# A change to a kernel

A Trainium2 kernel in Tile for eight cores. Each change is traced through the code before it is run; then its result is given, and at the end why.

## The inputs

From the reference program:

~~~python
D_MODEL = 1024
BATCH = 1
SEQ = 256
DEPTH = 1
MIX_DIM = D_MODEL
HEAD_DIM = 64
ATTN_DIM = MIX_DIM // 2
N_ATTN_HEADS = ATTN_DIM // HEAD_DIM
POOL_DIM = MIX_DIM - ATTN_DIM
POOL_WINDOWS = (2, 4, 8, 16)
N_POOL_GROUPS = len(POOL_WINDOWS)
POOL_GROUP_DIM = POOL_DIM // N_POOL_GROUPS
Q_BLOCK = 128
IN_DIM = POOL_DIM + 3 * ATTN_DIM + N_ATTN_HEADS
N_EXPERT_GROUPS = 4
EXPERTS_PER_GROUP = 8
TOP_K = 2
D_EXPERT = D_MODEL // 2
PLE_DIM = 256
EPS = 1e-6
kernel_name = "hybrid_pool_fox_hmoe_ple"
_drawn_inputs = setup_float32
def setup_float32(seed: int = 0) -> dict:
    key = jax.random.key(0)
    ks = jax.random.split(key, 24)
    L, D, H = DEPTH, D_MODEL, N_ATTN_HEADS
    G, E, F = N_EXPERT_GROUPS, EXPERTS_PER_GROUP, D_EXPERT
    nrm = lambda k, shape, fan_in: jax.random.normal(k, shape, jnp.float32) * (fan_in ** -0.5)
    gain = lambda k, shape: 1.0 + 0.02 * jax.random.normal(k, shape, jnp.float32)
    return {
        "x": jax.random.normal(ks[0], (BATCH, SEQ, D), jnp.float32),
        "p": jax.random.normal(ks[1], (L, BATCH, SEQ, PLE_DIM), jnp.float32),
        "g_mix": gain(ks[2], (L, D)),
        "w_in": nrm(ks[3], (L, D, IN_DIM), D),
        "b_f": jnp.linspace(1.0, 4.0, H, dtype=jnp.float32)[None, :] + 0.1 * jax.random.normal(ks[4], (L, H), jnp.float32),
        "w_pool": nrm(ks[5], (L, N_POOL_GROUPS, POOL_GROUP_DIM, POOL_GROUP_DIM), POOL_GROUP_DIM),
        "s_pool": gain(ks[6], (L, POOL_DIM)),
        "w_out": nrm(ks[7], (L, MIX_DIM, D), MIX_DIM),
        "g_ffn": gain(ks[8], (L, D)),
        "w_grp": nrm(ks[9], (L, D, G), D),
        "b_grp": 0.01 * jax.random.normal(ks[10], (L, G), jnp.float32),
        "w_rt": nrm(ks[11], (L, D, G * E), D),
        "b_rt": 0.01 * jax.random.normal(ks[12], (L, G * E), jnp.float32),
        "w_e_gate": nrm(ks[13], (L, G, E, D, F), D),
        "w_e_up": nrm(ks[14], (L, G, E, D, F), D),
        "w_e_down": nrm(ks[15], (L, G, E, F, D), F),
        "g_ple": gain(ks[16], (L, D)),
        "w_ple_gate": nrm(ks[17], (L, D, D), D),
        "w_ple_proj": nrm(ks[18], (L, PLE_DIM, D), PLE_DIM),
        "g_final": gain(ks[19], (D,)),
    }
def setup_float32(seed=0):
    import zlib
    import numpy as np
    out = dict(_drawn_inputs(seed))
    spreads = {}
    factors = {'s_pool': 2.706,
     'b_grp': 8.0,
     'b_rt': 17.559,
     'g_ple': 64.0,
     'g_final': 8.009,
     'g_ffn': 3.869}
    for name, (base, spread) in spreads.items():
        noise = np.random.default_rng([zlib.crc32(name.encode()), seed]).standard_normal(out[name].shape)
        drawn = base * np.exp(spread * noise) if base else spread * noise
        out[name] = __import__('jax').numpy.asarray(drawn.astype(out[name].dtype))
    for name, factor in factors.items():
        out[name] = (out[name] * factor).astype(out[name].dtype)
    return out
def setup_inputs():
    return {k: jnp.asarray(v).astype(jnp.bfloat16) for k, v in setup_float32(0).items()}
~~~

## The kernel

This version passes the check below. Parts that the changes do not touch are left out, as marked.

~~~python
import numpy as np
import concourse.bass as bass
from concourse import mybir
BF = mybir.dt.bfloat16
F32 = mybir.dt.float32
ALU = mybir.AluOpType
ACT = mybir.ActivationFunctionType
AX = mybir.AxisListType
G = [list(range(8))]
D, S = 1024, 256
KD = 8
NE = 4
CAP = 32
EPS = 1e-6
NEG = -1e30
PAIR = ("core_a", "core_b")
ALL = ("core_a", "core_b", "hbm")
def input_shard_spec():
    return {
        "w_e_gate": (None, PAIR, "hbm", None, None),
        "w_e_up": (None, PAIR, "hbm", None, None),
        "w_e_down": (None, PAIR, "hbm", None, None),
        "w_pool": (None, PAIR, None, "hbm"),
        "s_pool": (None, ALL),
        "b_f": (None, ALL),
        "w_ple_gate": (None, None, ALL),
        "w_ple_proj": (None, None, ALL),
        "g_final": (ALL,),
    }
def place_tables():
    out = np.zeros((8, 128, S), np.float32)
    for c in range(8):
        for q in range(128):
            out[c, q, 128 * (q // 16 % 2) + 16 * c + q % 16] = 1.0
    return out
def kernel(tc, ins, outs):
    nc = tc.nc
    V, A, T, P, Q = nc.vector, nc.scalar, nc.tensor, nc.gpsimd, nc.sync
    wtab = nc.inline_tensor(np.repeat(np.array([2, 2, 4, 4, 8, 8, 16, 16], np.float32), 128).reshape(8, 128), name="window_table")
    places = nc.inline_tensor(place_tables().astype(mybir.dt.np(BF)), name="place_tables")
    pid = nc.sync.partition_id()
    with (
        tc.sbuf_pool(name="big", bufs=1) as big,
        tc.sbuf_pool(name="sb", bufs=1) as sb,
        tc.psum_pool(name="ps", bufs=1) as ps,
    ):
        def pa(shape, dt=F32, name="pa"):
            return ps.tile(shape, dt, tag="A", bufs=2, name=name)
        def pb(shape, dt=F32, name="pb"):
            return ps.tile(shape, dt, tag="B", bufs=2, name=name)
        def pc(shape, dt=F32, name="pc"):
            return ps.tile(shape, dt, tag="C", bufs=4, name=name)
        x0 = sb.tile([128, 2, D], BF, name="x0", tag="s1")
        xap = ins["x"][0]
        for a in range(2):
            Q.dma_start(out=x0[:, a, :], in_=xap[a * 128 : (a + 1) * 128, :])
        g8 = sb.tile([8, 128], BF, name="g8")
        A.dma_start(out=g8[:], in_=ins["g_mix"][0].rearrange("(k p) -> k p", p=128))
        g8f = sb.tile([8, 128], BF, name="g8f")
        A.dma_start(out=g8f[:], in_=ins["g_ffn"][0].rearrange("(k p) -> k p", p=128))
        wr_b = sb.tile([128, KD, 36], BF, name="wr_b")
        A.dma_start(out=wr_b[:, :, 4:36], in_=ins["w_rt"][0].rearrange("(k p) c -> p k c", p=128))
        win = big.tile([128, KD, 336], BF, name="win")
        wsrc = ins["w_in"][0].rearrange("(k p) c -> p k c", p=128)
        pg = nc.sync.snap(pid // 2)
        for i in range(2):
            Q.dma_start(out=win[:, :, 64 * i : 64 * i + 64], in_=wsrc[:, :, bass.ds(pid * 64 + 512 * (i + 1), 64)])
        Q.dma_start(out=win[:, :, 128:129], in_=wsrc[:, :, bass.ds(pid + 2048, 1)])
        bf_b = sb.tile([128, 1], BF, name="bf_b")
        Q.dma_start(out=bf_b[:], in_=ins["b_f"][0:1, :].broadcast_to([128, 1]))
        Q.dma_start(out=win[:, :, 144:272], in_=wsrc[:, :, bass.ds(pg * 128, 128)])
        Q.dma_start(out=win[:, :, 272:336], in_=wsrc[:, :, bass.ds(pid * 64 + 1536, 64)])
        win_w = sb.tile([128, 1], F32, name="win_w")
        Q.dma_start(out=win_w[:], in_=wtab[bass.ds(pid, 1), :].rearrange("o p -> p o"))
        wpool_b = sb.tile([128, 64], BF, name="wpool_b")
        Q.dma_start(out=wpool_b[:], in_=ins["w_pool"][0, 0])
        sp_b = sb.tile([64, 1], BF, name="sp_b")
        Q.dma_start(out=sp_b[:], in_=ins["s_pool"][0].rearrange("(p o) -> p o", o=1))
        wout = big.tile([128, D], BF, name="wout")
        Q.dma_start(out=wout[0:64, :], in_=ins["w_out"][0, bass.ds(pid * 64, 64), :])
        Q.dma_start(out=wout[64:128, :], in_=ins["w_out"][0, bass.ds(pid * 64 + 512, 64), :])
        big_dmas = []
        def load(out, in_):
            d = Q.dma_start(out=out, in_=in_)
            if len(big_dmas) >= 4:
                tc.add_manual_dep(d.ins, big_dmas[-4].ins.name,
                                  mybir.DependencyInfo(mybir.DependencyClass.Sync, mybir.DependencyReason.DATA),
                                  reason="pace the weight stream")
            big_dmas.append(d)
        g4 = sb.tile([4, 256], BF, name="g4")
        br_b = sb.tile([1, 36], BF, name="br_b")
        pin = sb.tile([128, 2, 256], BF, name="pin")
        g8p = sb.tile([8, 128], BF, name="g8p")
        gfin = sb.tile([128, 128], BF, name="gfin")
        place = sb.tile([128, S], BF, name="place")
        xo = sb.tile([32, D], BF, name="xo")
        small = [
            (wr_b[:, :, 0:4], ins["w_grp"][0].rearrange("(k p) c -> p k c", p=128)),
            (g4[:], ins["g_ffn"][0].rearrange("(j f) -> j f", j=4)),
            (xo[0:16, :], xap[bass.ds(pid * 16, 16), :]),
            (xo[16:32, :], xap[bass.ds(pid * 16 + 128, 16), :]),
            (br_b[:, 0:4], ins["b_grp"][0:1, :]),
            (br_b[:, 4:36], ins["b_rt"][0:1, :]),
            (g8p[:], ins["g_ple"][0].rearrange("(j q) -> j q", j=8)),
            (gfin[:], ins["g_final"].rearrange("(o q) -> o q", o=1).broadcast_to([128, 128])),
            (place[:], places[bass.ds(pid, 1), :, :].rearrange("o p t -> (o p) t")),
        ]
        wg = big.tile([128, NE, KD, 512], BF, name="wg")
        wu = big.tile([128, NE, KD, 512], BF, name="wu")
        wd = big.tile([128, NE, 4, D], BF, name="wd")
        for w, n in ((wg, "w_e_gate"), (wu, "w_e_up")):
            for h in range(4):
                for e in range(NE):
                    load(w[:, e, h * 2 : h * 2 + 2, :],
                         ins[n][0, 0, e].rearrange("(k p) f -> p k f", p=128)[:, h * 2 : h * 2 + 2, :])
                    if small:
                        o, i_ = small.pop(0)
                        Q.dma_start(out=o, in_=i_)
        for j in range(4):
            for e in range(NE):
                load(wd[:, e, :, j * 256 : (j + 1) * 256],
                     ins["w_e_down"][0, 0, e].rearrange("(k p) f -> p k f", p=128)[:, :, j * 256 : (j + 1) * 256])
        wpg = big.tile([128, 8, 128], BF, name="wpg")
        wpp = big.tile([128, 2, 128], BF, name="wpp")
        load(pin[:], ins["p"][0, 0].rearrange("(a p) f -> p a f", p=128))
        load(wpp[:], ins["w_ple_proj"][0].rearrange("(k p) q -> p k q", p=128))
        for j in range(8):
            Q.dma_start(out=wpg[16 * j : 16 * j + 16, :, :],
                        in_=ins["w_ple_gate"][0, 128 * j : 128 * j + 128, :].rearrange("(r i) q -> i r q", r=8))
        with tc.manual_schedule(engines={mybir.EngineType.PE, mybir.EngineType.Activation, mybir.EngineType.DVE}):
            diff = sb.tile([128, 128], F32, name="diff")
            P.iota(diff[:], pattern=[[1, 128]], base=0, channel_multiplier=-1, allow_small_or_imprecise_dtypes=True)
            half = sb.tile([128, 2], F32, name="half")
            P.memset(half[:], -0.5)
            uinc = sb.tile([128, 256], F32, name="uinc")
            P.memset(uinc[:, 128:256], 1.0)
            onesb = sb.tile([128, 128], BF, name="onesb")
            P.memset(onesb[:], 1.0)
            scv = sb.tile([128, 1], F32, name="scv")
            P.memset(scv[:], 1.0)
            e4a = sb.tile([4, 128], F32, name="e4a")
            P.iota(e4a[:], pattern=[[1, 128]], base=0, channel_multiplier=-32, allow_small_or_imprecise_dtypes=True)
            tpos = sb.tile([128, 128], F32, name="tpos")
            P.iota(tpos[:], pattern=[[1, 128]], base=1, channel_multiplier=0, allow_small_or_imprecise_dtypes=True)
            slot2 = sb.tile([128, 128], F32, name="slot2")
            P.iota(slot2[:], pattern=[[1, 128]], base=CAP - 1000, channel_multiplier=0, allow_small_or_imprecise_dtypes=True)
            slot = sb.tile([128, CAP], F32, name="slot")
            P.iota(slot[:], pattern=[[1, CAP]], base=-1000, channel_multiplier=0, allow_small_or_imprecise_dtypes=True)
            dblk = sb.tile([128, 128], F32, name="dblk")
            for b in range(4):
                P.iota(dblk[32 * b : 32 * b + 32, :], pattern=[[0, 4], [1, 32]], base=0, channel_multiplier=-1,
                       allow_small_or_imprecise_dtypes=True)
            lg = sb.tile([32, 8], F32, name="lg")
            P.memset(lg[:], NEG)
            key = sb.tile([32, 8], F32, name="key")
            P.memset(key[:], 3e38)
            key2 = sb.tile([32, 8], F32, name="key2")
            P.memset(key2[:], 3e38)
            idb = sb.tile([128, 128], BF, name="idb")
            V.tensor_scalar(idb[:], diff[:], 0.0, None, ALU.is_equal)
            id8 = sb.tile([128, 128], BF, name="id8")
            V.tensor_scalar(id8[:], diff[:], 0.0, 0.125, ALU.is_equal, ALU.mult)
            id32 = sb.tile([128, 128], F32, name="id32")
            V.tensor_scalar(id32[:], diff[:], 0.0, None, ALU.is_equal)
            V.tensor_scalar(uinc[:, 0:128], diff[:], 0.0, None, ALU.is_ge)
            ustr = sb.tile([128, 128], BF, name="ustr")
            V.tensor_scalar(ustr[:], diff[:], 0.0, None, ALU.is_gt)
            mneg = sb.tile([128, 128], BF, name="mneg")
            V.tensor_scalar(mneg[:], diff[:], 0.0, NEG, ALU.is_gt, ALU.mult)
            blk = sb.tile([128, 128], F32, name="blk")
            V.tensor_scalar(blk[:], dblk[:], 0.0, None, ALU.is_equal)
            wide = sb.tile([128, 240], BF, name="wide")
            P.memset(wide[:], 0.0)
            with nc.allow_low_precision("the sum of one-hot rows is exact"):
                V.tensor_reduce(wide[:, 112:128], idb[:].rearrange("p (r i) -> p i r", i=16), AX.X, ALU.add)
            e4b = sb.tile([4, 128], F32, name="e4b")
            V.tensor_scalar(e4b[:], e4a[:], 32.0, None, ALU.is_lt)
            e4 = sb.tile([4, 128], BF, name="e4")
            V.scalar_tensor_tensor(e4[:], e4a[:], 0.0, e4b[:], ALU.is_ge, ALU.mult)
            def rstd(src, n, name, mul=1.0):
                v_ = sb.tile([128, n], F32, name=name + "_v")
                V.tensor_scalar(v_[:], src, mul / D, EPS * mul, ALU.mult, ALU.add)
                r_ = sb.tile([128, n], F32, name=name + "_r")
                P.tensor_tensor(r_[:], v_[:], half[:, 0:n], ALU.pow)
                return r_
            def heat(n, pool=pa):
                warm = pool([128, 128], name="warm")
                for _ in range(n):
                    T.matmul(warm[:], idb[:], id8[:], start=True, stop=True)
            def heat4(n):
                warm = pc([128, 512], name="warm")
                for _ in range(n):
                    T.matmul(warm[:], idb[:], wout[:, 0:512], start=True, stop=True)
            heat(10, pb)
            gps = pa([128, 8], BF, "gps")
            T.transpose(gps[:], g8[:], idb[0:8, 0:8])
            gT = sb.tile([128, 8], F32, name="gT")
            V.tensor_copy(gT[:], gps[:])
            gpf = pa([128, 8], BF, "gpf")
            T.transpose(gpf[:], g8f[:], idb[0:8, 0:8])
            gfT = sb.tile([128, 8], F32, name="gfT")
            V.tensor_copy(gfT[:], gpf[:])
            gw = sb.tile([128, KD, 36], F32, name="gw")
            ghl = sb.tile([128, KD, 2, 36], BF, name="ghl")
            P.tensor_tensor(gw[:], wr_b[:], gfT[:].rearrange("p (k o) -> p k o", o=1).broadcast_to([128, KD, 36]), ALU.mult)
            P.tensor_copy(ghl[:, :, 0, :], gw[:])
            P.tensor_tensor(ghl[:, :, 1, :], gw[:], ghl[:, :, 0, :], ALU.subtract)
            ss0 = sb.tile([128, 2], F32, name="ss0")
            junk = sb.tile([128, D], BF, name="junk")
            xts = [pc([128, 2, 256], BF, "xt") for q in range(4)]
            for a in range(2):
                A.activation(junk[:], x0[:, a, :], ACT.Square, accum_out=ss0[:, a : a + 1])
                for k in range(KD):
                    T.transpose(xts[k // 2][:, k % 2, a * 128 : a * 128 + 128], x0[:, a, k * 128 : k * 128 + 128], idb[:])
            heat(6, pb)
            xh = sb.tile([128, KD, 256], BF, name="xh", tag="s3")
            xl = sb.tile([128, KD, 256], BF, name="xl", tag="s4")
            z = sb.tile([128, 2, 336], F32, name="z")
            zqs = [pa([128, 144], name="zq") for a in range(2)]
            korder = (0, 2, 4, 6, 1, 3, 5, 7)
            def zmm(zt, a, k, src, c0, c1):
                T.matmul(zt[:, 0 : c1 - c0], src[:, k, a * 128 : a * 128 + 128], win[:, k, c0:c1],
                         start=(src is xh and k == 0), stop=(src is xl and k == KD - 1))
            for i, k in enumerate(korder):
                xt = xts[k // 2][:, k % 2, :]
                A.activation(xh[:, k, :], xt, ACT.Copy, scale=gT[:, k : k + 1])
                V.scalar_tensor_tensor(xl[:, k, :], xt, gT[:, k : k + 1], xh[:, k, :], ALU.mult, ALU.subtract)
                if i == 1:
                    rs0 = rstd(ss0[:], 2, "n0")
            for i in range(KD + 1):
                for a in range(2):
                    if i < KD:
                        zmm(zqs[a], a, korder[i], xh, 0, 129)
                for a in range(2):
                    if i > 0:
                        zmm(zqs[a], a, korder[i - 1], xl, 0, 129)
            bf32 = sb.tile([128, 1], F32, name="bf32")
# ... lines 238 to 247 left out
            fl = sb.tile([128, 2], F32, name="fl")
            V.tensor_scalar(fl[:], z[:, :, 128], bf32[:], None, ALU.add)
            nab = sb.tile([128, 2], F32, name="nab")
            V.scalar_tensor_tensor(nab[:], fl[:], -1.0, fl[:], ALU.mult, ALU.min)
            A.activation(nab[:], nab[:], ACT.Softplus)
            qT = sb.tile([64, 256], F32, name="qT")
            kT = sb.tile([64, 256], F32, name="kT")
            A.mul(qT[:], qk[:, 0, :], 0.125)
            V.tensor_copy(kT[:], qk[:, 1, :])
            nlf = sb.tile([128, 2], F32, name="nlf")
            V.scalar_tensor_tensor(nlf[:], fl[:], 0.0, nab[:], ALU.min, ALU.subtract)
            nlb = sb.tile([128, 2, 128], F32, name="nlb")
# ... lines 260 to 263 left out
            mx = sb.tile([128, 2], F32, name="mx")
            sm = sb.tile([128, 2], F32, name="sm")
            rsm = sb.tile([128, 2], F32, name="rsm")
            pr = sb.tile([128, 2, 256], F32, name="pr", tag="s5")
            prn = sb.tile([128, 2, 256], F32, name="prn", tag="s6")
            sps = [pa([128, 256], name="sp") for a in range(2)]
            def scores(a):
                n = 128 * (a + 1)
                sp = sps[a]
                T.matmul(sp[:, 0:n], qT[:, a * 128 : a * 128 + 128], kT[:, 0:n], start=True, stop=False)
                T.matmul(sp[:, 0:n], nlb[:, 0, :], uinc[:, 0:n], start=False, stop=False)
                if a == 1:
                    T.matmul(sp[:, 128:256], nlb[:, 1, :], uinc[:, 0:128], start=False, stop=False)
                T.matmul(sp[:, n - 128 : n], idb[:], mneg[:], start=False, stop=True)
            def soft(a):
                n = 128 * (a + 1)
                V.tensor_reduce(mx[:, a : a + 1], sps[a][:, 0:n], AX.X, ALU.max, negate=True)
                A.activation(pr[:, a, 0:n], sps[a][:, 0:n], ACT.Exp, bias=mx[:, a : a + 1], accum_out=sm[:, a : a + 1])
            def norm(a):
                n = 128 * (a + 1)
                V.reciprocal(rsm[:, a : a + 1], sm[:, a : a + 1])
                V.tensor_scalar(prn[:, a, 0:n], pr[:, a, 0:n], rsm[:, a : a + 1], None, ALU.mult)
# ... lines 286 to 288 left out
            mtab = sb.tile([128, 3, 128], F32, name="mtab")
            band = sb.tile([128, 2, 128], F32, name="band")
            rcnt = sb.tile([128, 128], F32, name="rcnt")
            rwin = sb.tile([128, 1], F32, name="rwin")
            V.tensor_scalar(band[:, 0, :], diff[:], win_w[:], None, ALU.is_lt)
            V.tensor_scalar(band[:, 1, :], diff[:], 128.0, win_w[:], ALU.add, ALU.is_lt)
            V.tensor_scalar(rcnt[:], tpos[:], win_w[:], None, ALU.min)
            V.reciprocal(rcnt[:], rcnt[:])
# ... lines 297 to 309 left out
            norm(1)
            wpool = sb.tile([128, 64], F32, name="wpool")
            V.tensor_copy(wpool[:], wpool_b[:])
            V.tensor_copy(scv[0:64, :], sp_b[:])
            wop = pa([128, KD, 128], BF, "wop")
            for k in range(KD):
                T.transpose(wop[:, k, :], wout[:, k * 128 : k * 128 + 128], idb[:])
            woT = sb.tile([128, KD, 128], BF, name="woT")
            A.copy(woT[:], wop[:])
            ops = []
            for a in range(2):
                for h in range(2):
                    op = pc([128, 512], name="op")
                    T.matmul(op[:], id8[:], x0[:, a, 512 * h : 512 * h + 512], start=True, stop=False)
                    ops.append(op)
            dp = pb([128, 256], name="dp")
            T.matmul(dp[:, 0:128], z[:, 0, 144:272], mtab[:, 0, :], start=True, stop=True)
            T.matmul(dp[:, 128:256], z[:, 0, 144:272], mtab[:, 1, :], start=True, stop=False)
            pt = pa([128, 3, 128], name="pt")
            T.transpose(pt[:, 0, :], prn[:, 0, 0:128], id32[:])
            T.matmul(dp[:, 128:256], z[:, 1, 144:272], mtab[:, 2, :], start=False, stop=True)
            dT = sb.tile([128, 256], F32, name="dT")
            V.tensor_copy(dT[:], dp[:])
            T.transpose(pt[:, 1, :], prn[:, 1, 0:128], id32[:])
            T.transpose(pt[:, 2, :], prn[:, 1, 128:256], id32[:])
            Mp = pa([128, 2, 36], name="Mp")
            for k in range(KD):
                T.matmul(Mp[:], woT[:, k, :], ghl[:, k, :, :], start=(k == 0), stop=(k == KD - 1))
            prT = sb.tile([128, 3, 128], F32, name="prT")
            A.copy(prT[:], pt[:])
            mxs = [pb([128, 128], name="mixp") for a in range(2)]
            for a in range(2):
                T.matmul(mxs[a][0:64, :], wpool[:], dT[:, a * 128 : a * 128 + 128], start=True, stop=True)
# ... lines 343 to 345 left out
            M0 = sb.tile([128, 36], F32, name="M0")
            V.tensor_copy(M0[:], Mp[:, 0, :])
            M1 = sb.tile([128, 36], F32, name="M1")
            V.tensor_tensor(M1[:], M0[:], Mp[:, 1, :], ALU.add)
            Mh = sb.tile([128, 36], BF, name="Mh")
            V.tensor_copy(Mh[:], M1[:])
            Ml = sb.tile([128, 36], BF, name="Ml")
            V.tensor_tensor(Ml[:], M1[:], Mh[:], ALU.subtract)
            mh = sb.tile([128, 256], BF, name="mh")
            ml = sb.tile([128, 256], BF, name="ml")
            for a in range(2):
                c = slice(a * 128, a * 128 + 128)
                A.activation(mh[:, c], mxs[a][:], ACT.Copy, scale=scv[:])
                V.scalar_tensor_tensor(ml[:, c], mxs[a][:], scv[:], mh[:, c], ALU.mult, ALU.subtract)
            parts = [sb.tile([128, D], BF, name="part%d" % a, tag="s2%d" % a) for a in range(2)]
            for a in range(2):
                for h in range(2):
                    T.matmul(ops[2 * a + h][:], mh[:, a * 128 : a * 128 + 128], wout[:, 512 * h : 512 * h + 512], start=False, stop=True)
                A.copy(parts[a][:, 0:512], ops[2 * a][:])
                V.tensor_copy(parts[a][:, 512:1024], ops[2 * a + 1][:])
            plp = pa([128, 2, 36], name="plp")
            for a in range(2):
                c = slice(a * 128, a * 128 + 128)
# ... lines 369 to 371 left out
            pl = sb.tile([128, 2, 36], F32, name="pl")
            A.copy(pl[:], plp[:])
            recs = [sb.tile([128, 4, 256], BF, name="rec%d" % a, tag="r%d" % a) for a in range(2)]
            plr = sb.tile([32, 9, 36], F32, name="plr")
            with tc.collective(replica_groups=G, shared_outs=[recs[0][:], recs[1][:], plr[:, 0:8, :]], sems=3) as cc:
                incs = [cc.remote_dma_broadcast_einops(recs[a][:].rearrange("p j f -> p (j f)"), parts[a][:], remote_sem=cc.sems[a],
                                                       rearrange="R (S p) f -> S (R p) f") for a in range(2)]
                i2 = cc.remote_dma_broadcast_einops(plr[:, 0:8, :], pl[:], remote_sem=cc.sems[2], rearrange="R (S p) a e -> S (a p) R e")
                for a in range(2):
                    cc.wait_inc(cc.sems[a], incs[a], acquire=[recs[a][:]])
                cc.wait_inc(cc.sems[2], i2, acquire=[plr[:, 0:8, :]])
            xop = pb([128, KD, 32], BF, "xop")
            for k in range(KD):
                T.transpose(xop[:, k, :], xo[:, k * 128 : k * 128 + 128], idb[0:32, 0:32])
            xoT = sb.tile([128, KD, 32], BF, name="xoT")
            V.tensor_copy(xoT[:], xop[:])
            xlp = pb([32, 36], name="xlp")
            for k in range(KD):
                for i in range(2):
                    T.matmul(xlp[:], xoT[:, k, :], ghl[:, k, i, :], start=(k == 0 and i == 0), stop=(k == KD - 1 and i == 1))
            A.copy(plr[:, 8, :], xlp[:])
            heat4(0)
            gain = sb.tile([128, 256], F32, name="gain")
            gps2 = pb([128, 256], name="gps2")
            T.matmul(gps2[:], e4[:], g4[:], start=True, stop=True)
            A.copy(gain[:], gps2[:])
            gpl = sb.tile([128, 1], F32, name="gpl")
            gqp = pb([128, 8], BF, "gqp")
            T.transpose(gqp[:], g8p[:], idb[0:8, 0:8])
            ownp = pa([128, 16], BF, "ownp")
            T.transpose(ownp[:], place[0:16, 0:128], idb[0:16, 0:16])
            gq = sb.tile([128, 8], F32, name="gq")
            V.tensor_copy(gq[:], gqp[:])
            gx = sb.tile([128, 8, 16], F32, name="gx")
            V.tensor_tensor(gx[:], ownp[:].rearrange("p (o i) -> p o i", o=1).broadcast_to([128, 8, 16]),
                            gq[:].rearrange("p (j o) -> p j o", o=1).broadcast_to([128, 8, 16]), ALU.mult)
            glp = pa([128, 1], name="glp")
            T.matmul(glp[:], gx[:].rearrange("p j i -> p (j i)"), uinc[:, 255:256], start=True, stop=True)
            V.tensor_scalar(gpl[:], glp[:], 16.0, None, ALU.mult)
            brp = pb([32, 36], name="brp")
            T.matmul(brp[:], onesb[0:1, 0:32], br_b[:], start=True, stop=True)
            br = sb.tile([32, 36], F32, name="br")
            V.tensor_copy(br[:], brp[:])
            lsum = sb.tile([32, 36], F32, name="lsum")
            V.tensor_reduce(lsum[:], plr[:].rearrange("p r e -> p e r"), AX.X, ALU.add)
            h1a = pa([128, 256], name="h1a")
            h1b = pb([128, 256], name="h1b")
            for a in range(2):
                for dst in (h1b, h1a):
# ... lines 421 to 424 left out
            s1 = sb.tile([128, 1], F32, name="s1_")
# ... lines 426 to 428 left out
            hg = sb.tile([128, 256], F32, name="hg")
            V.tensor_tensor(hg[:], h1a[:], gain[:], ALU.mult)
            rs1 = rstd(ssb[:], 1, "n1")
            m1b = sb.tile([128, 256], BF, name="m1b")
            A.activation(m1b[:], hg[:], ACT.Copy, scale=rs1[:])
            le = sb.tile([32, 32], F32, name="le")
            V.scalar_tensor_tensor(lg[:, 0:4], lsum[:, 0:4], rs1[0:32, :], br[:, 0:4], ALU.mult, ALU.add)
            V.scalar_tensor_tensor(le[:], lsum[:, 4:36], rs1[0:32, :], br[:, 4:36], ALU.mult, ALU.add)
            top = sb.tile([32, 8], F32, name="top")
            V.max(top[:], lg[:])
            V.tensor_copy(key[:, 0:1], top[:, 0:1])
            lgr = sb.tile([32, 8], F32, name="lgr")
            V.match_replace(lgr[:], key[:], lg[:], -3e38)
            pen = sb.tile([32, 4], F32, name="pen")
            V.tensor_scalar(pen[:], lgr[:, 0:4], -2e38, NEG, ALU.is_gt, ALU.mult)
            ngm = sb.tile([32, 1], F32, name="ngm")
            V.tensor_scalar(ngm[:], top[:, 0:1], -1.0, None, ALU.mult)
            ge = sb.tile([32, 4], F32, name="ge")
            gs = sb.tile([32, 1], F32, name="gs")
            A.activation(ge[:], lg[:, 0:4], ACT.Exp, bias=ngm[:], accum_out=gs[:])
            lm = sb.tile([32, 4, 8], F32, name="lm")
# ... lines 450 to 452 left out
            top2 = sb.tile([32, 8], F32, name="top2")
            V.max(top2[:], lmf)
            V.tensor_copy(key2[:, 0:2], top2[:, 0:2])
            lmr = sb.tile([32, 32], F32, name="lmr")
            V.match_replace(lmr[:], key2[:], lmf, -3e38)
            selm = sb.tile([32, 32], F32, name="selm")
            V.tensor_scalar(selm[:], lmr[:], -2e38, None, ALU.is_lt)
            nv1 = sb.tile([32, 1], F32, name="nv1")
            V.tensor_scalar(nv1[:], top2[:, 0:1], -1.0, None, ALU.mult)
            ee = sb.tile([32, 32], F32, name="ee")
            A.activation(ee[:], lmf, ACT.Exp, bias=nv1[:])
            e2 = sb.tile([32, 1], F32, name="e2")
            A.activation(e2[:], top2[:, 1:2], ACT.Exp, bias=nv1[:])
            den = sb.tile([32, 1], F32, name="den")
            V.scalar_tensor_tensor(den[:], e2[:], 1.0, gs[:], ALU.add, ALU.mult)
            rden = sb.tile([32, 1], F32, name="rden")
            V.reciprocal(rden[:], den[:])
            comb = sb.tile([32, 32], F32, name="comb")
            V.scalar_tensor_tensor(comb[:], ee[:], rden[:], selm[:], ALU.mult, ALU.mult)
            h1h = sb.tile([128, 256], BF, name="h1h")
            h1l = sb.tile([128, 256], BF, name="h1l")
            A.copy(h1h[:], h1b[:])
            V.tensor_tensor(h1l[:], h1a[:], h1h[:], ALU.subtract)
            mn = sb.tile([128, 8, 256], BF, name="mn", tag="s4")
            cb = sb.tile([128, 2, NE], F32, name="cb")
# ... lines 478 to 482 left out
            mask = sb.tile([128, 2, NE], BF, name="mask")
            V.tensor_scalar(mask[:], cb[:], 0.0, None, ALU.is_gt)
            base = [sb.tile([128, 2, 2, 256], F32, name="base%d" % h, tag="s2%d" % h) for h in range(2)]
# ... lines 486 to 502 left out
            pos = sb.tile([128, 2 * NE], F32, name="pos")
            V.scalar_tensor_tensor(pos[:], mask[:].rearrange("p a e -> p (a e)"), -1000.0,
                                   posp[:].rearrange("p a e -> p (a e)"), ALU.mult, ALU.add)
            sel = sb.tile([128, 2, 128], BF, name="sel")
# ... lines 507 to 510 left out
            cnt = sb.tile([1, 1], mybir.dt.int32, name="cnt")
            V.tensor_reduce(cnt[:], cntp[:], AX.X, ALU.max)
            pw = sb.tile([128, 2, 128], BF, name="pw")
# ... lines 514 to 518 left out
            xg = sb.tile([128, KD, 128], BF, name="xg", tag="s3")
# ... lines 520 to 533 left out
            pwT = sb.tile([128, 2, 128], BF, name="pwT")
# ... lines 535 to 538 left out
            with tc.If(most > CAP, preferred_fallthrough_block=True):
                xg2 = sb.tile([128, KD, 128], BF, name="xg2", tag="r0")
                fb = sb.tile([128, 2048], BF, name="fb", tag="r1")
                sg2 = sb.tile([128, 512], F32, name="sg2", tag="s5")
                ys2 = sb.tile([128, D], BF, name="ys2", tag="s6")
# ... lines 544 to 591 left out
            sg = sb.tile([128, 512], F32, name="sg", tag="s5")
            act = sb.tile([128, 512], BF, name="act")
            for dst, w in ((gt, wg), (up, wu)):
                for k in range(KD):
                    for e in range(NE):
                        r = slice(32 * e, 32 * e + 32)
                        T.matmul(dst[r, :], xg[:, k, r], w[:, e, k, :], start=(k == 0), stop=(k == KD - 1))
            A.activation(sg[:], gt[:], ACT.Silu)
            atp = pa([128, 4, 128], BF, "atp")
            aT = sb.tile([128, 4, 128], BF, name="aT")
            for h in range(2):
                V.tensor_tensor(act[:, h * 256 : h * 256 + 256], sg[:, h * 256 : h * 256 + 256], up[:, h * 256 : h * 256 + 256], ALU.mult)
                for f in (2 * h, 2 * h + 1):
                    T.transpose(atp[:, f, :], act[:, f * 128 : f * 128 + 128], idb[:])
                A.copy(aT[:, 2 * h : 2 * h + 2, :], atp[:, 2 * h : 2 * h + 2, :])
            ysl = sb.tile([128, 4, 256], BF, name="ysl", tag="s6")
            ysb = sb.tile([128, 4, 2, 256], BF, name="ysb", tag="s1")
            yrec = [sb.tile([128, 2, 256], BF, name="yrec%d" % j) for j in range(4)]
            def down(j):
                yp = pb([128, 256], name="yp")
                for f in range(4):
                    for e in range(NE):
                        r = slice(32 * e, 32 * e + 32)
                        T.matmul(yp[r, :], aT[:, f, r], wd[:, e, f, j * 256 : (j + 1) * 256], start=(f == 0), stop=(f == 3))
                A.copy(ysl[:, j, :], yp[:])
            def scat(j):
                for b in range(2):
                    sc = pc([128, 256], name="sc")
                    c = slice(b * 128, b * 128 + 128)
                    T.matmul(sc[:], ysl[:, j, c], pwT[:].rearrange("p a t -> p (a t)"), start=True, stop=True)
                    V.tensor_tensor(ysb[:, j, b, :], sc[:], base[j // 2][:, j % 2, b, :], ALU.add)
            down(0)
            down(1)
# ... lines 625 to 631 left out
            with tc.collective(replica_groups=G, shared_outs=[t[:] for t in yrec], sems=4) as cc:
                incs = [cc.remote_dma_broadcast_einops(yrec[j][:], ysb[:, j, :, :], remote_sem=cc.sems[j],
                                                       rearrange="R (S i) b t -> S (R i) b t") for j in range(4)]
                for j in range(4):
                    cc.wait_inc(cc.sems[j], incs[j], acquire=[yrec[j][:]])
            ysum = pa([128, 256], name="ysum")
            ysu2 = pc([128, 256], name="ysu2")
            for js in (range(6), range(6, 8)):
                for dst in (ysum, ysu2):
                    for jj in js:
                        T.matmul(dst[:], wide[:, 112 - 16 * jj : 240 - 16 * jj], yrec[jj // 2][:, jj % 2, :],
                                 start=(jj == 0), stop=(jj == 7))
            m2 = sb.tile([128, 256], BF, name="m2")
            V.tensor_scalar(m2[:], ysum[:], gpl[:], None, ALU.mult)
            sq = sb.tile([128, 256], BF, name="sq")
            A.activation(sq[:], ysu2[:], ACT.Square)
            h2 = sb.tile([128, 256], F32, name="h2")
            A.copy(h2[:], ysu2[:])
            heat4(2)
            ssp = pb([128, 2], name="ssp")
            for a in range(2):
                T.matmul(ssp[:, a : a + 1], sq[:, a * 128 : a * 128 + 128], onesb[:, 0:1], start=True, stop=True)
            sso = sb.tile([128, 2], F32, name="sso")
            V.tensor_copy(sso[:], ssp[:])
            ptp = pa([128, 2, 2, 128], BF, "ptp")
            for a in range(2):
                for k in range(2):
                    T.transpose(ptp[:, k, a, :], pin[:, a, k * 128 : k * 128 + 128], idb[:])
            pT = sb.tile([128, 2, 256], BF, name="pT")
            V.tensor_copy(pT[:], ptp[:].rearrange("p k a t -> p k (a t)"))
            pj = pb([128, 2, 128], name="pj")
            for a in range(2):
                for k in range(2):
                    T.matmul(pj[:, a, :], pT[:, k, a * 128 : a * 128 + 128], wpp[:, k, :], start=(k == 0), stop=(k == 1))
            heat4(3)
            proj = sb.tile([128, 2, 128], F32, name="proj")
            V.tensor_scalar(proj[:], pj[:], 0.5, None, ALU.mult)
            m2T = sb.tile([128, 8, 256], BF, name="m2T")
            ssr = sb.tile([128, 9, 2], F32, name="ssr")
            P.memset(ssr[:, 8, :], D * EPS)
            resT = sb.tile([128, 256], F32, name="resT")
            with tc.collective(replica_groups=G, shared_outs=[m2T[:], ssr[:, 0:8, :], resT[:]], sems=3) as cc:
                i1 = cc.remote_dma_broadcast_einops(m2T[:], m2[:], remote_sem=cc.sems[0], repeat="R p t -> S p R t")
                i2 = cc.remote_dma_broadcast_einops(ssr[:, 0:8, :], sso[:], remote_sem=cc.sems[1], repeat="R p a -> S p R a")
                i3 = cc.remote_dma_broadcast_einops(resT[:], h2[:], remote_sem=cc.sems[2], rearrange="R (S i) t -> S (R i) t")
# ... lines 677 to 679 left out
            gtp = [pc([128, 128], name="gtp") for a in range(2)]
            rsp = pa([128, 2, 128], name="rsp")
            for a in range(2):
                for r in range(8):
                    T.matmul(gtp[a][:], m2T[:, r, a * 128 : a * 128 + 128], wpg[:, r, :], start=(r == 0), stop=(r == 7))
                if a == 0:
                    for c in range(2):
                        T.transpose(rsp[:, c, :], resT[:, c * 128 : c * 128 + 128], id32[:])
            sst = sb.tile([128, 2], F32, name="sst")
            V.tensor_reduce(sst[:], ssr[:].rearrange("p r a -> p a r"), AX.X, ALU.add)
            rs2 = sb.tile([128, 2], F32, name="rs2")
            P.tensor_tensor(rs2[:], sst[:], half[:], ALU.pow)
            hp = sb.tile([128, 2, 128], F32, name="hp")
            V.tensor_tensor(hp[:], rsp[:], proj[:], ALU.add)
            th = sb.tile([128, 2, 128], F32, name="th")
            gv = sb.tile([128, 2, 128], F32, name="gv")
            h3 = sb.tile([128, 2, 128], F32, name="h3")
            og = sb.tile([128, 2, 128], BF, name="og")
            s3 = sb.tile([128, 2], F32, name="s3_")
            for a in range(2):
                A.activation(th[:, a, :], gtp[a][:], ACT.Tanh, scale=rs2[:, a : a + 1])
            for a in range(2):
                V.tensor_tensor(gv[:, a, :], th[:, a, :], proj[:, a, :], ALU.mult)
            for a in range(2):
                V.tensor_tensor(h3[:, a, :], gv[:, a, :], hp[:, a, :], ALU.add)
                A.activation(junk[:, a * 128 : a * 128 + 128], h3[:, a, :], ACT.Square, accum_out=s3[:, a : a + 1])
            for a in range(2):
                V.scalar_tensor_tensor(og[:, a, :], h3[:, a, :], 32.0, gfin[:], ALU.mult, ALU.mult)
            of = sb.tile([128, 8, 2, 128], BF, name="of")
            s3r = sb.tile([128, 9, 2], F32, name="s3r")
            P.memset(s3r[:, 8, :], D * EPS)
# ... lines 711 to 716 left out
            s3t = sb.tile([128, 2], F32, name="s3t")
            V.tensor_reduce(s3t[:], s3r[:].rearrange("p r a -> p a r"), AX.X, ALU.add)
            rs3 = sb.tile([128, 2], F32, name="rs3")
            P.tensor_tensor(rs3[:], s3t[:], half[:], ALU.pow)
            ob = sb.tile([128, 2, 8, 128], BF, name="ob")
# ... lines 722 to 728 left out
~~~

## The check

Each version is built for the chip and then run in the instruction-level simulator with its race detector on. The run must end, and the outputs must be finite and agree with the reference within bounds. A version can fail by a data race, a semaphore race, a deadlock, NaN or inf, wrong values, a read of memory that it has not written, or a refusal by the build. The simulator fills memory that was never written with NaN and refuses most reads of bytes that still belong to an earlier tile. Tile gives a tile its slot at its first write; tiles of one tag take their slots in the order in which the code first writes them, while other ready work may be reordered; a deadlock over slots is found when the kernel is built.

## Change 1, to the kernel above

~~~diff
--- before.py
+++ after.py
@@ -27,17 +27,14 @@
         "w_ple_proj": (None, None, ALL),
         "g_final": (ALL,),
     }
-def place_tables():
-    out = np.zeros((8, 128, S), np.float32)
-    for c in range(8):
-        for q in range(128):
-            out[c, q, 128 * (q // 16 % 2) + 16 * c + q % 16] = 1.0
-    return out
+def own_tokens():
+    q = np.arange(128)
+    return np.stack([128 * (q // 16 % 2) + 16 * c + q % 16 for c in range(8)]).astype(np.float32)
 def kernel(tc, ins, outs):
     nc = tc.nc
     V, A, T, P, Q = nc.vector, nc.scalar, nc.tensor, nc.gpsimd, nc.sync
     wtab = nc.inline_tensor(np.repeat(np.array([2, 2, 4, 4, 8, 8, 16, 16], np.float32), 128).reshape(8, 128), name="window_table")
-    places = nc.inline_tensor(place_tables().astype(mybir.dt.np(BF)), name="place_tables")
+    otab = nc.inline_tensor(own_tokens(), name="own_tokens")
     pid = nc.sync.partition_id()
     with (
         tc.sbuf_pool(name="big", bufs=1) as big,
@@ -56,10 +53,12 @@
             Q.dma_start(out=x0[:, a, :], in_=xap[a * 128 : (a + 1) * 128, :])
         g8 = sb.tile([8, 128], BF, name="g8")
         A.dma_start(out=g8[:], in_=ins["g_mix"][0].rearrange("(k p) -> k p", p=128))
-        g8f = sb.tile([8, 128], BF, name="g8f")
-        A.dma_start(out=g8f[:], in_=ins["g_ffn"][0].rearrange("(k p) -> k p", p=128))
-        wr_b = sb.tile([128, KD, 36], BF, name="wr_b")
-        A.dma_start(out=wr_b[:, :, 4:36], in_=ins["w_rt"][0].rearrange("(k p) c -> p k c", p=128))
+        gfb = sb.tile([128, KD], BF, name="gfb")
+        A.dma_start(out=gfb[:], in_=ins["g_ffn"][0].rearrange("(p k) -> p k", k=KD))
+        wrt = sb.tile([128, KD, 32], BF, name="wrt")
+        A.dma_start(out=wrt[:], in_=ins["w_rt"][0].rearrange("(p k) c -> p k c", k=KD))
+        wgr = sb.tile([128, KD, 4], BF, name="wgr")
+        A.dma_start(out=wgr[:], in_=ins["w_grp"][0].rearrange("(p k) c -> p k c", k=KD))
         win = big.tile([128, KD, 336], BF, name="win")
         wsrc = ins["w_in"][0].rearrange("(k p) c -> p k c", p=128)
         pg = nc.sync.snap(pid // 2)
@@ -91,19 +90,18 @@
         br_b = sb.tile([1, 36], BF, name="br_b")
         pin = sb.tile([128, 2, 256], BF, name="pin")
         g8p = sb.tile([8, 128], BF, name="g8p")
-        gfin = sb.tile([128, 128], BF, name="gfin")
-        place = sb.tile([128, S], BF, name="place")
+        gf1 = sb.tile([1, 128], BF, name="gf1")
+        otok = sb.tile([128, 1], F32, name="otok")
         xo = sb.tile([32, D], BF, name="xo")
         small = [
-            (wr_b[:, :, 0:4], ins["w_grp"][0].rearrange("(k p) c -> p k c", p=128)),
             (g4[:], ins["g_ffn"][0].rearrange("(j f) -> j f", j=4)),
             (xo[0:16, :], xap[bass.ds(pid * 16, 16), :]),
             (xo[16:32, :], xap[bass.ds(pid * 16 + 128, 16), :]),
             (br_b[:, 0:4], ins["b_grp"][0:1, :]),
             (br_b[:, 4:36], ins["b_rt"][0:1, :]),
             (g8p[:], ins["g_ple"][0].rearrange("(j q) -> j q", j=8)),
-            (gfin[:], ins["g_final"].rearrange("(o q) -> o q", o=1).broadcast_to([128, 128])),
-            (place[:], places[bass.ds(pid, 1), :, :].rearrange("o p t -> (o p) t")),
+            (gf1[:], ins["g_final"].rearrange("(o q) -> o q", o=1)),
+            (otok[:], otab[bass.ds(pid, 1), :].rearrange("o p -> p o")),
         ]
         wg = big.tile([128, NE, KD, 512], BF, name="wg")
         wu = big.tile([128, NE, KD, 512], BF, name="wu")
@@ -146,6 +144,9 @@
             P.iota(slot2[:], pattern=[[1, 128]], base=CAP - 1000, channel_multiplier=0, allow_small_or_imprecise_dtypes=True)
             slot = sb.tile([128, CAP], F32, name="slot")
             P.iota(slot[:], pattern=[[1, CAP]], base=-1000, channel_multiplier=0, allow_small_or_imprecise_dtypes=True)
+            itok = sb.tile([128, S], BF, name="itok")
+            P.iota(itok[:], pattern=[[1, S]], base=0, channel_multiplier=0, allow_small_or_imprecise_dtypes=True)
+            place = sb.tile([128, S], BF, name="place")
             dblk = sb.tile([128, 128], F32, name="dblk")
             for b in range(4):
                 P.iota(dblk[32 * b : 32 * b + 32, :], pattern=[[0, 4], [1, 32]], base=0, channel_multiplier=-1,
@@ -196,13 +197,11 @@
             T.transpose(gps[:], g8[:], idb[0:8, 0:8])
             gT = sb.tile([128, 8], F32, name="gT")
             V.tensor_copy(gT[:], gps[:])
-            gpf = pa([128, 8], BF, "gpf")
-            T.transpose(gpf[:], g8f[:], idb[0:8, 0:8])
-            gfT = sb.tile([128, 8], F32, name="gfT")
-            V.tensor_copy(gfT[:], gpf[:])
             gw = sb.tile([128, KD, 36], F32, name="gw")
             ghl = sb.tile([128, KD, 2, 36], BF, name="ghl")
-            P.tensor_tensor(gw[:], wr_b[:], gfT[:].rearrange("p (k o) -> p k o", o=1).broadcast_to([128, KD, 36]), ALU.mult)
+            gfk = gfb[:].rearrange("p (k o) -> p k o", o=1)
+            P.tensor_tensor(gw[:, :, 0:4], wgr[:], gfk.broadcast_to([128, KD, 4]), ALU.mult)
+            P.tensor_tensor(gw[:, :, 4:36], wrt[:], gfk.broadcast_to([128, KD, 32]), ALU.mult)
             P.tensor_copy(ghl[:, :, 0, :], gw[:])
             P.tensor_tensor(ghl[:, :, 1, :], gw[:], ghl[:, :, 0, :], ALU.subtract)
             ss0 = sb.tile([128, 2], F32, name="ss0")
@@ -313,7 +312,7 @@
             V.tensor_copy(scv[0:64, :], sp_b[:])
             wop = pa([128, KD, 128], BF, "wop")
             for k in range(KD):
-                T.transpose(wop[:, k, :], wout[:, k * 128 : k * 128 + 128], idb[:])
+                T.transpose(wop[:, k, :], wout[:].rearrange("p (q k) -> p k q", k=KD)[:, k, :], idb[:])
             woT = sb.tile([128, KD, 128], BF, name="woT")
             A.copy(woT[:], wop[:])
             ops = []
@@ -382,7 +381,7 @@
                 cc.wait_inc(cc.sems[2], i2, acquire=[plr[:, 0:8, :]])
             xop = pb([128, KD, 32], BF, "xop")
             for k in range(KD):
-                T.transpose(xop[:, k, :], xo[:, k * 128 : k * 128 + 128], idb[0:32, 0:32])
+                T.transpose(xop[:, k, :], xo[:].rearrange("p (q k) -> p k q", k=KD)[:, k, :], idb[0:32, 0:32])
             xoT = sb.tile([128, KD, 32], BF, name="xoT")
             V.tensor_copy(xoT[:], xop[:])
             xlp = pb([32, 36], name="xlp")
@@ -395,6 +394,11 @@
             gps2 = pb([128, 256], name="gps2")
             T.matmul(gps2[:], e4[:], g4[:], start=True, stop=True)
             A.copy(gain[:], gps2[:])
+            V.tensor_scalar(place[:], itok[:], otok[:], None, ALU.is_equal)
+            gfin = sb.tile([128, 128], BF, name="gfin")
+            gfp = pb([128, 128], name="gfp")
+            T.matmul(gfp[:], onesb[0:1, :], gf1[:], start=True, stop=True)
+            A.copy(gfin[:], gfp[:])
             gpl = sb.tile([128, 1], F32, name="gpl")
             gqp = pb([128, 8], BF, "gqp")
             T.transpose(gqp[:], g8p[:], idb[0:8, 0:8])
@@ -642,7 +646,8 @@
                         T.matmul(dst[:], wide[:, 112 - 16 * jj : 240 - 16 * jj], yrec[jj // 2][:, jj % 2, :],
                                  start=(jj == 0), stop=(jj == 7))
             m2 = sb.tile([128, 256], BF, name="m2")
-            V.tensor_scalar(m2[:], ysum[:], gpl[:], None, ALU.mult)
+            V.tensor_scalar(m2[:, 0:128], ysum[:, 0:128], gpl[:], None, ALU.mult)
+            A.activation(m2[:, 128:256], ysu2[:, 128:256], ACT.Copy, scale=gpl[:])
             sq = sb.tile([128, 256], BF, name="sq")
             A.activation(sq[:], ysu2[:], ACT.Square)
             h2 = sb.tile([128, 256], F32, name="h2")
@@ -689,8 +694,6 @@
             V.tensor_reduce(sst[:], ssr[:].rearrange("p r a -> p a r"), AX.X, ALU.add)
             rs2 = sb.tile([128, 2], F32, name="rs2")
             P.tensor_tensor(rs2[:], sst[:], half[:], ALU.pow)
-            hp = sb.tile([128, 2, 128], F32, name="hp")
-            V.tensor_tensor(hp[:], rsp[:], proj[:], ALU.add)
             th = sb.tile([128, 2, 128], F32, name="th")
             gv = sb.tile([128, 2, 128], F32, name="gv")
             h3 = sb.tile([128, 2, 128], F32, name="h3")
@@ -699,9 +702,9 @@
             for a in range(2):
                 A.activation(th[:, a, :], gtp[a][:], ACT.Tanh, scale=rs2[:, a : a + 1])
             for a in range(2):
-                V.tensor_tensor(gv[:, a, :], th[:, a, :], proj[:, a, :], ALU.mult)
-            for a in range(2):
-                V.tensor_tensor(h3[:, a, :], gv[:, a, :], hp[:, a, :], ALU.add)
+                V.scalar_tensor_tensor(gv[:, a, :], th[:, a, :], 1.0, proj[:, a, :], ALU.add, ALU.mult)
+            for a in range(2):
+                V.tensor_tensor(h3[:, a, :], gv[:, a, :], rsp[:, a, :], ALU.add)
                 A.activation(junk[:, a * 128 : a * 128 + 128], h3[:, a, :], ACT.Square, accum_out=s3[:, a : a + 1])
             for a in range(2):
                 V.scalar_tensor_tensor(og[:, a, :], h3[:, a, :], 32.0, gfin[:], ALU.mult, ALU.mult)
~~~

### Trace

1. The diff, in order.
- `place_tables` (8×128×256) becomes `own_tokens` (8×128 fp32), inlined as `otab`.
- `g8f` and `wr_b` become `gfb` [128,8], `wrt` [128,8,32] and `wgr` [128,8,4], loaded on the ACT queue with the split `(p k)` in place of `(k p)`.
- `small` drops the `w_grp`, broadcast `gfin` and `place` loads, and gains `gf1` [1,128] and `otok` [128,1].
- A Pool iota fills `itok` (bf16); `place` is only declared there.
- `gpf` (tag A) and `gfT` go; `gw` is built by two Pool multiplies.
- The `wop` and `xop` transposes read with column step 8.
- `place` is computed on DVE; `gfp` (tag B) and an ACT copy produce `gfin`.
- `m2` is written half by DVE and half by ACT.
- `hp` goes; `gv` and `h3` are regrouped.

2. Token table. Old one-hot column for core c, row q: `128 * (q // 16 % 2) + 16 * c + q % 16`. The new list holds the same expression. `np.stack` of eight 128-vectors has shape (8,128), and `otab[bass.ds(pid, 1), :].rearrange("o p -> p o")` gives [128,1], matching `otok`. For c=0, q=0 the value is 0; for c=3, q=20 it is 128+48+4=180; for c=7, q=127 it is 128+112+15=255. `place[:]` is `itok == otok`.

3. Is bf16 exact for `itok`? Its values are 0 to 255, and bf16 has eight significant bits, so every integer up to 256 is exact. The iota carries `allow_small_or_imprecise_dtypes=True`. The comparison takes an fp32 [128,1] scalar, and DVE computes in fp32 internally by the Trainium skill's "VectorE: DVE Perf Modes", so 180 matches only 180. The table equals the old one.

4. Is `place` written before its first printed read? The write is `V.tensor_scalar(place[:], itok[:], otok[:], None, ALU.is_equal)`, after the `gain` copy. The first printed read is `T.transpose(ownp[:], place[0:16, 0:128], ...)`, later in the code. Its inputs have writers: the Pool iota for `itok`, the Q load for `otok`. Rows 0..15 have q//16=0, so their ones lie in columns 16c..16c+15, inside 0:128. Omitted lines before the write might read `place`, but nothing printed shows that.

5. Does the DVE wait for `otok` close a cycle? The eight `small` entries pop after loads 1 to 8, so `otok` issues after the `wg` load h=1, e=3. Pacing makes load n depend on load n-4, which is a DMA into untouched `wg`. No compute result is in that chain, so `otok` arrives and DVE proceeds. All eight entries are popped well before the 32 gate/up loads end, so `gf1` is also loaded.

6. Permuted contraction index. New `wrt[p,k,:]` is row 8p+k, `wgr[p,k,:]` likewise, and `gfb[p,k]` is g_ffn[8p+k]. `ghl[p,k,...]` therefore belongs to d=8p+k. In `wop`, `wout[:].rearrange("p (q k) -> p k q", k=KD)[:, k, :]` takes columns k, k+8, ..., k+1016; after transposition `woT[q,k,row]` is wout[row,8q+k]. Trip k=0, q=0: d=0 on both sides; k=3, q=50: d=403 on both; k=7, q=127: d=1023 on both. `Mp` sums each d once with its own weight. The same holds for `xop`: `xoT[q,k,t]` is x[t,8q+k], and `xlp` pairs it with `ghl[:, k, i, :]`. Are both users of `ghl` converted? The printed users are `Mp` and `xlp`, and both are. `M0` has mix rows on partitions, so the later `plp` stage sees no permutation.

7. Operand form of those transposes. The step is along the free dimension within a row; dim 0 remains one partition per step. The last column 7+8·127=1023 is inside the row. Outputs `wop[:, k, :]` (128 elements) and `xop[:, k, :]` (32 elements) are dense, even and start on 4-byte boundaries. The Trainium skill's "PSUM — Partial Sum Buffer" warns that 2-byte transposes write pairs and that stepped or odd outputs misplace data; only the input is stepped here, so each element lands at its address.

8. `gw`. The columns 0:4 come from `wgr` and 4:36 from `wrt`, together covering all 36. Both multiplies are on Pool with SBUF operands; the `gfk` broadcasts are [128,8,4] and [128,8,32]. `gfb` in bf16 holds the values `gfT` held in fp32. The copy into `ghl` reads all of `gw`, and Tile orders it after both writers. No printed line still names `gfT`, `g8f` or `wr_b`.

9. `gfin`. `T.matmul(gfp[:], onesb[0:1, :], gf1[:])` has K=1, lhsT [1,128] and rhs [1,128], both bf16 at partition 0; the output is 512 bytes per partition, within one bank. It multiplies by one, and `A.copy(gfin[:], gfp[:])` returns to bf16 exactly. Its reader is `og`, much later.

10. PSUM slots. Tag B now goes `xop`, `xlp`, `gps2`, `gfp`, `gqp`, `brp`, `h1b` over two slots. `gfp` may need `xlp` freed: the `plr` copy precedes on ACT. `gqp` may need `gps2` freed: the `gain` copy precedes. `brp` may need `gfp` freed: the `gfin` copy precedes and waits only on the `gfp` matmul. `h1b` needs `gqp` read, by the earlier `gq` copy. No releasing reader stands after the tile that needs its slot. In tag A, removing `gpf` leaves `gps` then the two `zq`; `zqs[1]` needs the `gT` copy, earlier on DVE.

11. `m2`. Columns 0:128 come from `ysum` on DVE, columns 128:256 from `ysu2` on ACT with `scale=gpl[:]`. Both accumulators get the same eight one-hot matmuls, so values agree. Tags A and C are different banks, so the parallel reads do not share one; `sq` and `h2` also read `ysu2` on ACT, which is one queue. Could the broadcast leave before the ACT half lands? `m2[:]` as the source depends on both writers, and Tile tracks them; `parts[a]` is likewise split between ACT and DVE before its send.

12. Final algebra. Old: th·proj + (rsp+proj). New: (th+1)·proj + rsp. These are equal apart from fp32 rounding. `h3` reads only `rsp` from PSUM, so there is one PSUM tensor input. `rsp` lives longer in tag A, yet its last reader precedes in code the omitted tail's possible tag A tiles. Tile makes DVE wait for the rsp transposes through the direct read that replaces `hp`'s.

13. Space. `hp` (1024 bytes), `wr_b` (576), `g8f` and `gfT` leave; `itok` (512), `wrt` (512), `gf1` (256) and a few narrow tiles come. Growth is absent or small.

14. Weighing. No fault was found on the printed lines. The riskiest new access is the step-8 read paired with the `(p k)` weight layout; the `ghl` build from `wrt`, `wgr` and `gfb` with the same split closes it. Residual risk lies in omitted readers of `place` or removed names. The forecast is that the version passes.

Verdict before the run: it passes the check (chance of passing: 90 in 100).

### Result

The version passed the check.

## Why change 1 passed

A near version deadlocked:

~~~text
concourse.bass_interp.DeadlockException: Deadlock detected!
Tile pr_418 (needed by I-426, InstActivation from kernel.py::280) is waiting for a slot of tag 's5' of pool 'sb' (bufs=1); all of that tag's slots are held by itok_231.
Tile wop_472 (needed by I-473, InstMatmult from kernel.py::315) is waiting for a slot of tag 'A' of pool 'ps' (bufs=2); all of that tag's slots are held by sp_420, sp_421.
If the tiles on a line above must be live at the same time, raise bufs= for their tag or give some of them another tag.
Core 0, ins I-463, InstActivation from kernel.py::280 deadlocked waiting for instruction I-426, InstActivation from kernel.py::280 to start in instruction I-463
[cut]
~~~

From that version to this one:

~~~diff
--- before.py
+++ after.py
@@ -145,5 +145,5 @@
             slot = sb.tile([128, CAP], F32, name="slot")
             P.iota(slot[:], pattern=[[1, CAP]], base=-1000, channel_multiplier=0, allow_small_or_imprecise_dtypes=True)
-            itok = sb.tile([128, S], F32, name="itok", tag="s5")
+            itok = sb.tile([128, S], BF, name="itok")
             P.iota(itok[:], pattern=[[1, S]], base=0, channel_multiplier=0, allow_small_or_imprecise_dtypes=True)
             place = sb.tile([128, S], BF, name="place")
~~~

The riskiest point is how long `itok` lives. Pool fills it early, but its only printed reader is `V.tensor_scalar(place[:], itok[:], otok[:], None, ALU.is_equal)`, far down the DVE order. In between, `pr`, which has tag `s5`, must be written by the Exp activation in `soft`. The line that keeps this right is `itok = sb.tile([128, S], BF, name="itok")`: with no tag argument the tile has a slot of its own.

The near version gave `itok` `tag="s5"`. Its message says that `pr_418`, needed by I-426, waits for the one `s5` slot held by `itok_231`. DVE is under `tc.manual_schedule`, so the `place` comparison stays behind `norm(1)`, which reads `pr` and `sm`. Exp needs the slot, the slot needs the `place` read, and that read follows work that needs Exp. The message's second line, `wop_472` waiting on tag `A` held by `sp_420` and `sp_421`, is likely a consequence: the score tiles are not released while Exp is blocked.

The deciding rule comes from the message and the code: with `bufs=1`, a tag's next tile is written only after the previous one's last reader. Keeping `itok` in BF loses nothing, since 0 to 255 are exact, and costs 512 bytes per partition against 1024 in F32. The pass is a simulator result; the chip was not run.

The trace in hindsight. The pass was forecast, but no step examined the SBUF tag of `itok`. Step 10 walked slot releases for the PSUM tags only, step 5 tested the DVE wait on `otok` alone, and step 13 counted `itok` as 512 bytes without asking how long it holds its slot. Steps 2, 3 and 6 closed the token table, its exactness and the index permutation soundly: 180, 255, 403 and 1023 recount correctly. The part of step 12 on later tag `A` tiles and the part of step 4 on earlier readers of `place` rested on left-out lines; the pass settles both for the simulator.

To carry over. When a change adds an SBUF tile that is filled early and read late under a manual schedule, check its tag: if another tile of that one-slot tag must be written before the late read, and the read stands behind that tile's consumers on the same engine, the build deadlocks.
